# Deferred up-weight split at each feed-forward entry, and interleaved first tiles in the output projection

A Trainium2 kernel in raw Bass, reviewed for correctness before it was run.

## The reference

~~~python
import jax, jax.numpy as jnp
from jax import lax
import numpy as np
D_MODEL = 1024
BATCH = 1
SEQ = 1024
DEPTH = 1
GRID_W = 64
ML_HEADS = 4
ML_DH = 128
ML_WIDTH = ML_HEADS * ML_DH
ML_CHUNK = 64
CONV_W = 5
NA_HEADS = 8
NA_DH = 64
NA_WIDTH = NA_HEADS * NA_DH
NA_KH_MAX = 8
NA_KW = 16
D_MIX = ML_WIDTH + NA_WIDTH
N_GATES = 4 * ML_HEADS
D_IN = 3 * ML_WIDTH + N_GATES + 3 * NA_WIDTH
SPLITS = (ML_WIDTH, 2 * ML_WIDTH, 3 * ML_WIDTH, 3 * ML_WIDTH + N_GATES,
          3 * ML_WIDTH + N_GATES + NA_WIDTH, 3 * ML_WIDTH + N_GATES + 2 * NA_WIDTH)
D_FF = 2816
EPS = 1e-6
kernel_name = "hybrid_mlstm_natten_macaron_encoder"
def rmsnorm(x, g):
    xf = x.astype(jnp.float32)
    y = xf * lax.rsqrt(jnp.mean(xf * xf, axis=-1, keepdims=True) + EPS)
    return (y * g.astype(jnp.float32)).astype(x.dtype)
def swiglu(x, w_gate, w_up, w_down):
    return (jax.nn.silu(x @ w_gate) * (x @ w_up)) @ w_down
def dwconv_centred(u, w, b):
    C = u.shape[-1]
    y = lax.conv_general_dilated(
        u, w[:, None, :].astype(u.dtype), window_strides=(1,),
        padding=[(CONV_W // 2, CONV_W // 2)],
        dimension_numbers=("NWC", "WIO", "NWC"), feature_group_count=C)
    return y + b
def mlstm_chunkwise(q, k, v, log_i, log_f):
    B, H, T, d = q.shape
    L = ML_CHUNK
    NC = T // L
    q = q.astype(jnp.float32).reshape(B, H, NC, L, d)
    k = k.astype(jnp.float32).reshape(B, H, NC, L, d)
    v = v.astype(jnp.float32).reshape(B, H, NC, L, d)
    li = log_i.reshape(B, H, NC, L)
    lf = log_f.reshape(B, H, NC, L)
    b = jnp.cumsum(lf, axis=-1)
    g = b[..., -1]
    a = g[..., None] - b + li
    m_loc = jnp.max(a, axis=-1)
    w = jnp.exp(a - m_loc[..., None])
    C_loc = jnp.einsum('bhnl,bhnld,bhnle->bhnde', w, v, k)
    n_loc = jnp.einsum('bhnl,bhnle->bhne', w, k)
    def step(carry, xs):
        C, n, m = carry
        g_k, ml_k, Cl_k, nl_k = xs
        m_new = jnp.maximum(g_k + m, ml_k)
        s_old = jnp.exp(g_k + m - m_new)
        s_loc = jnp.exp(ml_k - m_new)
        C_new = s_old[..., None, None] * C + s_loc[..., None, None] * Cl_k
        n_new = s_old[..., None] * n + s_loc[..., None] * nl_k
        return (C_new, n_new, m_new), (C, n, m)
    init = (jnp.zeros((B, H, d, d), jnp.float32), jnp.zeros((B, H, d), jnp.float32),
            jnp.zeros((B, H), jnp.float32))
    xs = (jnp.moveaxis(g, 2, 0), jnp.moveaxis(m_loc, 2, 0),
          jnp.moveaxis(C_loc, 2, 0), jnp.moveaxis(n_loc, 2, 0))
    _, (C0, n0, m0) = lax.scan(step, init, xs)
    C0 = jnp.moveaxis(C0, 0, 2)
    n0 = jnp.moveaxis(n0, 0, 2)
    m0 = jnp.moveaxis(m0, 0, 2)
    D = b[..., :, None] - b[..., None, :] + li[..., None, :]
    mask = np.tril(np.ones((L, L), dtype=bool))
    D = jnp.where(mask, D, -jnp.inf)
    inter = b + m0[..., None]
    m_t = jnp.maximum(inter, jnp.max(D, axis=-1))
    s = jnp.einsum('bhnld,bhnsd->bhnls', q, k) * jnp.exp(D - m_t[..., None])
    sc_inter = jnp.exp(inter - m_t)
    num = jnp.einsum('bhnls,bhnsd->bhnld', s, v) + \
        sc_inter[..., None] * jnp.einsum('bhnde,bhnle->bhnld', C0, q)
    den = jnp.sum(s, axis=-1) + sc_inter * jnp.einsum('bhne,bhnle->bhnl', n0, q)
    den = jnp.maximum(jnp.abs(den), jnp.exp(-m_t))
    h = num / den[..., None]
    return h.reshape(B, H, T, d)
def mlstm_mixer(c, v, o, gates, conv_w, conv_b, w_q, w_k, gn):
    B, T, _ = c.shape
    u = jax.nn.silu(dwconv_centred(c, conv_w, conv_b)).reshape(B, T, ML_HEADS, ML_DH)
    q = jnp.einsum('bthd,hde->bhte', u, w_q)
    k = jnp.einsum('bthd,hde->bhte', u, w_k) * (ML_DH ** -0.5)
    vh = v.reshape(B, T, ML_HEADS, ML_DH).transpose(0, 2, 1, 3)
    gt = gates.astype(jnp.float32).reshape(B, T, 2, 2, ML_HEADS).transpose(2, 3, 0, 4, 1)
    log_i = gt[:, 0]
    log_f = jax.nn.log_sigmoid(gt[:, 1])
    flip = lambda a: jnp.flip(a, axis=2)
    h_fwd = mlstm_chunkwise(q, k, vh, log_i[0], log_f[0])
    h_bwd = flip(mlstm_chunkwise(flip(q), flip(k), flip(vh), flip(log_i[1]), flip(log_f[1])))
    hs = (h_fwd + h_bwd).transpose(0, 2, 1, 3)
    hn = rmsnorm(hs, gn).reshape(B, T, ML_WIDTH)
    return (jax.nn.sigmoid(o.astype(jnp.float32)) * hn).astype(c.dtype)
def na_mixer(q, k, v, gq, gk, rpb):
    B, T, _ = q.shape
    rows = T // GRID_W
    kh = min(NA_KH_MAX, rows)
    qh = rmsnorm(q.reshape(B, T, NA_HEADS, NA_DH), gq) * (NA_DH ** -0.5)
    khd = rmsnorm(k.reshape(B, T, NA_HEADS, NA_DH), gk)
    to_grid = lambda a: a.reshape(B, rows, GRID_W, NA_HEADS, NA_DH).transpose(0, 3, 1, 2, 4)
    qg, kg = to_grid(qh), to_grid(khd)
    vg = to_grid(v.reshape(B, T, NA_HEADS, NA_DH))
    col_start = np.clip(np.arange(GRID_W) - NA_KW // 2, 0, GRID_W - NA_KW)
    col_idx = col_start[:, None] + np.arange(NA_KW)[None, :]
    dc_idx = col_idx - np.arange(GRID_W)[:, None] + (NA_KW - 1)
    def row_block(r):
        rs = jnp.clip(r - kh // 2, 0, rows - kh)
        k_rows = lax.dynamic_slice_in_dim(kg, rs, kh, axis=2)
        v_rows = lax.dynamic_slice_in_dim(vg, rs, kh, axis=2)
        k_win = k_rows[:, :, :, col_idx, :]
        v_win = v_rows[:, :, :, col_idx, :]
        q_r = lax.dynamic_index_in_dim(qg, r, axis=2, keepdims=False)
        s = jnp.einsum('bhcd,bhrcwd->bhcrw', q_r, k_win).astype(jnp.float32)
        dr = rs + jnp.arange(kh) - r + (NA_KH_MAX - 1)
        bias = rpb[:, dr][:, :, dc_idx].transpose(0, 2, 1, 3)
        s = s + bias[None].astype(jnp.float32)
        p = jax.nn.softmax(s.reshape(B, NA_HEADS, GRID_W, kh * NA_KW), axis=-1)
        p = p.reshape(B, NA_HEADS, GRID_W, kh, NA_KW).astype(v_win.dtype)
        return jnp.einsum('bhcrw,bhrcwd->bhcd', p, v_win)
    out = lax.map(row_block, jnp.arange(rows))
    return out.transpose(1, 0, 3, 2, 4).reshape(B, T, NA_WIDTH).astype(q.dtype)
def setup_inputs(seed: int = 0) -> dict:
    key = jax.random.key(seed)
    ks = jax.random.split(key, 24)
    nrm = lambda k, shape, s: jax.random.normal(k, shape, jnp.float32) * s
    gain = lambda k, shape: 1.0 + 0.02 * jax.random.normal(k, shape, jnp.float32)
    ig = 0.1 * jax.random.normal(ks[7], (DEPTH, 2, 1, ML_HEADS), jnp.float32)
    fg = jnp.linspace(3.0, 6.0, ML_HEADS, dtype=jnp.float32) + \
        0.1 * jax.random.normal(ks[8], (DEPTH, 2, 1, ML_HEADS), jnp.float32)
    b_gates = jnp.concatenate([ig, fg], axis=2).reshape(DEPTH, N_GATES)
    return {
        "x": nrm(ks[0], (BATCH, SEQ, D_MODEL), 1.0),
        "norm_ffn1": gain(ks[1], (DEPTH, D_MODEL)),
        "w1_gate": nrm(ks[2], (DEPTH, D_MODEL, D_FF), D_MODEL ** -0.5),
        "w1_up": nrm(ks[3], (DEPTH, D_MODEL, D_FF), D_MODEL ** -0.5),
        "w1_down": nrm(ks[4], (DEPTH, D_FF, D_MODEL), D_FF ** -0.5),
        "norm_mix": gain(ks[5], (DEPTH, D_MODEL)),
        "w_in": nrm(ks[6], (DEPTH, D_MODEL, D_IN), D_MODEL ** -0.5),
        "b_gates": b_gates,
        "conv_w": nrm(ks[9], (DEPTH, CONV_W, ML_WIDTH), CONV_W ** -0.5),
        "conv_b": nrm(ks[10], (DEPTH, ML_WIDTH), 0.02),
        "w_q_ml": nrm(ks[11], (DEPTH, ML_HEADS, ML_DH, ML_DH), ML_DH ** -0.5),
        "w_k_ml": nrm(ks[12], (DEPTH, ML_HEADS, ML_DH, ML_DH), ML_DH ** -0.5),
        "gn_ml": gain(ks[13], (DEPTH, ML_HEADS, ML_DH)),
        "gq_na": gain(ks[14], (DEPTH, NA_DH)),
        "gk_na": gain(ks[15], (DEPTH, NA_DH)),
        "rpb": nrm(ks[16], (DEPTH, NA_HEADS, 2 * NA_KH_MAX - 1, 2 * NA_KW - 1), 0.1),
        "w_out": nrm(ks[17], (DEPTH, D_MIX, D_MODEL), D_MIX ** -0.5),
        "norm_ffn2": gain(ks[18], (DEPTH, D_MODEL)),
        "w2_gate": nrm(ks[19], (DEPTH, D_MODEL, D_FF), D_MODEL ** -0.5),
        "w2_up": nrm(ks[20], (DEPTH, D_MODEL, D_FF), D_MODEL ** -0.5),
        "w2_down": nrm(ks[21], (DEPTH, D_FF, D_MODEL), D_FF ** -0.5),
        "norm_final": gain(ks[22], (DEPTH, D_MODEL)),
    }
def reference(x, norm_ffn1, w1_gate, w1_up, w1_down, norm_mix, w_in, b_gates, conv_w,
              conv_b, w_q_ml, w_k_ml, gn_ml, gq_na, gk_na, rpb, w_out, norm_ffn2,
              w2_gate, w2_up, w2_down, norm_final):
    for l in range(DEPTH):
        x = x + 0.5 * swiglu(rmsnorm(x, norm_ffn1[l]), w1_gate[l], w1_up[l], w1_down[l])
        h = rmsnorm(x, norm_mix[l])
        proj = h @ w_in[l]
        c_ml, v_ml, o_ml, g_ml, q_na, k_na, v_na = jnp.split(proj, SPLITS, axis=-1)
        y_ml = mlstm_mixer(c_ml, v_ml, o_ml, g_ml + b_gates[l], conv_w[l], conv_b[l],
                           w_q_ml[l], w_k_ml[l], gn_ml[l])
        y_na = na_mixer(q_na, k_na, v_na, gq_na[l], gk_na[l], rpb[l])
        x = x + jnp.concatenate([y_ml, y_na], axis=-1) @ w_out[l]
        x = x + 0.5 * swiglu(rmsnorm(x, norm_ffn2[l]), w2_gate[l], w2_up[l], w2_down[l])
        x = rmsnorm(x, norm_final[l])
    return x
_drawn_inputs = setup_inputs
def setup_inputs(seed=0):
    import zlib
    import numpy as np
    out = dict(_drawn_inputs(seed))
    spreads = {}
    factors = {'norm_ffn1': 4.553,
     'norm_mix': 2.786,
     'gn_ml': 8.0,
     'gq_na': 8.0,
     'gk_na': 8.0,
     'rpb': 6.412,
     'norm_ffn2': 7.81,
     'norm_final': 2.823}
    for name, (base, spread) in spreads.items():
        noise = np.random.default_rng([zlib.crc32(name.encode()), seed]).standard_normal(out[name].shape)
        drawn = base * np.exp(spread * noise) if base else spread * noise
        out[name] = __import__('jax').numpy.asarray(drawn.astype(out[name].dtype))
    for name, factor in factors.items():
        out[name] = (out[name] * factor).astype(out[name].dtype)
    return out
~~~

## The kernel before

This version passed the check below.

Parts that the change does not touch are left out, as marked.

~~~python
from contextlib import ExitStack
import concourse.bass as bass
from concourse import mybir
F32 = mybir.dt.float32
F32R = mybir.dt.float32r
ALU = mybir.AluOpType
ACT = mybir.ActivationFunctionType
AX = mybir.AxisListType
P = 128
KB = 1024
BANK = 512
EPS = 1e-6
T = 1024
D = 1024
DFF = 2816
TT = T // P
KD = D // P
HALVES = T // BANK
NF = DFF // P
NCH = NF // 2
GRID_W = 64
GRID_H = T // GRID_W
MLH, MLD = 4, 128
MLW = MLH * MLD
TAPS = 5
NAH, NAD = 8, 64
NAW = NAH * NAD
PAIRS = NAH // 2
WIN_H, WIN_W = 8, 16
NDR, NDC = 2 * WIN_H - 1, 2 * WIN_W - 1
NGATE = 4 * MLH
DIN = 3 * MLW + NGATE + 3 * NAW
NC, DIRS = T // P, 2
UD = MLH * NC
U = DIRS * UD
FWD, BWD = slice(0, UD), slice(UD, U)
LOWEST = -3.0e38
WARM_UP = 32
EARLY = 4
NEG = -1.0e30
class Memory:
# ... lines 42 to 45 left out
    def semaphore(self, name):
        self.semaphores.append(self.nc.alloc_semaphore(name))
# ... lines 48 to 54 left out
AT_SMALL = 0
AT_X = 7
AT_H = 39
AT_W = 103
AT_REST = 135
def make_identity(nc, mem):
    ident = mem.at("ident", AT_SMALL, [P, P])
    identity_zeroed = mem.semaphore("identity_zeroed")
    identity_made = mem.semaphore("identity_made")
# ... lines 64 to 75 left out
class Norm:
    def __init__(self, nc, mem, tag, x, gain, ident, banks):
        sem = lambda s: mem.semaphore(f"{tag}_{s}")
# ... lines 79 to 150 left out
        for tile in {4: (0, 1), 5: (2, 3)}.get(t, ()):
            self.scale(dve, tile)
    def vector_before_last(self, dve):
        self.lo_parts(dve, 0)
    def vector_tail(self, dve):
        pass
    def tensor_tail(self, pe, part):
        self.transposes(pe, 0, part)
    def sync_tail(self, sp):
        pass
    def pool_tail(self, pool):
        pass
def start(nc, x, x_dram, ffn, ident, banks):
    warm = ffn.mem.semaphore("warm")
    x_loaded = [ffn.mem.semaphore(f"x_loaded{t}") for t in range(TT)]
    norm = ffn.norm
    with nc.Block() as block:
        @block.sync
        def _(sp):
            for t in range(TT):
                if t == 4:
                    norm.load(sp)
                    ffn.prefetch(sp)
                sp.dma_start(x[:, t, :], x_dram[t * P:(t + 1) * P, :]).then_inc(x_loaded[t], 16)
        @block.scalar
        def _(act):
            load_table(act, ffn.mem, ident, ACT.Sqrt, "sqrt")
            norm.scalar_tail(act, lambda eng, t: eng.wait_ge(x_loaded[t], 16),
                             lambda act: ffn.high_gate_up(act, 0, 0, (0,)))
            ffn.high_gate_up(act, 0, 0, (1,))
        @block.vector
        def _(dve):
            norm.mean(dve, 0)
            for t in range(4):
                norm.scale(dve, t)
            ffn.low_gate_up(dve, 0, 0, (0,))
            norm.vector_before_last(dve)
            ffn.low_gate_up(dve, 0, 0, (1,))
        @block.tensor
        def _(pe):
            for n in range(WARM_UP):
                last = pe.matmul(banks[7][:, 0:P], ident[:], ident[:], start=True, stop=True)
            last.then_inc(warm, 1)
            norm.tensor_tail(pe, 0)
            norm.tensor_tail(pe, 1)
            pe.wait_ge(warm, 1)
    return x_loaded
def split_product(pe, out, w_hi, w_lo, r_hi, r_lo, first, last):
    pe.matmul(out, w_hi, r_hi, start=first, stop=False)
    pe.matmul(out, w_hi, r_lo, start=False, stop=False)
    return pe.matmul(out, w_lo, r_hi, start=False, stop=last)
class FeedForward:
    def __init__(self, nc, mem, tag, x, gain, w_gate, w_up, w_down, ident, banks):
        self.nc, self.mem, self.tag, self.x, self.banks = nc, mem, tag, x, banks
        self.norm = Norm(nc, mem, tag, x, gain, ident, banks)
        self.raw_gate = mem.at(f"{tag}_raw_gate", AT_REST + 32, [P, KD, 2 * P])
        self.raw_up = mem.at(f"{tag}_raw_up", AT_REST + 40, [P, KD, 2 * P])
        self.raw_down = mem.at(f"{tag}_raw_down", AT_REST + 48, [P, 2, D])
        self.gate_v = w_gate.rearrange("o (k p) f -> p (o k) f", p=P)
        self.up_v = w_up.rearrange("o (k p) f -> p (o k) f", p=P)
        self.down_v = w_down.rearrange("o (f p) d -> p (o f) d", p=P)
        self.gate_loaded, self.up_loaded, self.down_loaded = (
            mem.semaphore(f"{tag}_{s}_loaded") for s in ("gate", "up", "down"))
        self.w_hi = mem.at(f"{tag}_w_hi", AT_W, [P, 2, 2, KD, P], F32R)
        self.w_lo = mem.at(f"{tag}_w_lo", AT_W + 16, [P, 2, 2, KD, P], F32R)
        self.gate_up_hi = mem.semaphore(f"{tag}_gate_up_hi")
        self.gate_up_split = mem.semaphore(f"{tag}_gate_up_split")
    def load_gate_up(self, sp, c):
        cols = bass.ds(c * (2 * P), 2 * P)
        sp.dma_start(self.raw_gate[:], self.gate_v[:, :, cols]).then_inc(self.gate_loaded, 16)
        sp.dma_start(self.raw_up[:], self.up_v[:, :, cols]).then_inc(self.up_loaded, 16)
    def load_down(self, sp, c):
        sp.dma_start(self.raw_down[:], self.down_v[:, bass.ds(c * 2, 2), :]).then_inc(self.down_loaded, 16)
    def prefetch(self, sp):
        self.load_gate_up(sp, 0)
        self.load_down(sp, 0)
    def high_gate_up(self, a, j, k, which=(0, 1)):
        for m in which:
            raw, loaded = ((self.raw_gate, self.gate_loaded), (self.raw_up, self.up_loaded))[m]
            a.wait_ge(loaded, (j - k) * 8 + 16)
            a.activation(self.w_hi[:, k, m], raw[:, :, k * P:(k + 1) * P], ACT.Copy).then_inc(self.gate_up_hi, 1)
    def low_gate_up(self, dve, j, k, which=(0, 1)):
        for m in which:
            raw = (self.raw_gate, self.raw_up)[m]
            dve.wait_ge(self.gate_up_hi, j * 2 + (m + 1))
            low = dve.tensor_tensor(self.w_lo[:, k, m], raw[:, :, k * P:(k + 1) * P], self.w_hi[:, k, m].bitcast(F32),
                                    ALU.subtract)
        if 1 in which:
            low.then_inc(self.gate_up_split, 1)
    def scalar_head(self, a):
        self.high_gate_up(a, 0, 0)
    def vector_head(self, dve):
        self.low_gate_up(dve, 0, 0)
    def run(self, x_here, x_scratch, next_phase):
        feed_forward(self, x_here, x_scratch, next_phase)
        return self.stored
def feed_forward(ffn, x_here, x_scratch, next_phase):
    follower = next_phase.norm
    nc, mem, tag, x, banks, norm = ffn.nc, ffn.mem, ffn.tag, ffn.x, ffn.banks, ffn.norm
    raw_gate, raw_up, raw_down = ffn.raw_gate, ffn.raw_up, ffn.raw_down
    down_loaded, w_hi, w_lo, gate_up_split = ffn.down_loaded, ffn.w_hi, ffn.w_lo, ffn.gate_up_split
    sem = lambda s: mem.semaphore(f"{tag}_{s}")
    act_hi = mem.at(f"{tag}_act_hi", AT_REST, [P, 4, T], F32R)
    act_lo = mem.at(f"{tag}_act_lo", AT_REST + 16, [P, 4, T], F32R)
    down_hi = mem.at(f"{tag}_down_hi", AT_REST + 56, [P, 2, D], F32R)
    down_lo = mem.at(f"{tag}_down_lo", AT_REST + 64, [P, 2, D], F32R)
    last_down_hi = mem.at(f"{tag}_last_down_hi", AT_REST + 32, [P, 2, D], F32R)
    last_down_lo = mem.at(f"{tag}_last_down_lo", AT_REST + 40, [P, 2, D], F32R)
    silu = mem.at(f"{tag}_silu", AT_SMALL + 1, [P, BANK])
    act = mem.at(f"{tag}_act", AT_SMALL + 3, [P, BANK])
    down_hi_ready = sem("down_hi_ready")
    down_split = sem("down_split")
    gate_up_done = sem("gate_up_done")
    silu_ready = sem("silu_ready")
    act_ready = sem("act_ready")
    act_hi_ready = sem("act_hi_ready")
    act_split = sem("act_split")
    down_done = sem("down_done")
    added = sem("added")
    stored = ffn.stored = sem("stored")
    OUT = TT * HALVES
    def chunks(eng, step):
# ... lines 273 to 277 left out
    LAST = OUT * (NCH - 1)
    x_added = lambda eng, t: eng.wait_ge(added, LAST + HALVES * (t + 1))
    with nc.Block() as block:
        @block.sync
        def _(sp):
            def step(c, parity, first):
                sp.wait_ge(gate_up_split, 2 * c)
                ffn.load_gate_up(sp, c)
                sp.wait_ge(down_split, c)
                ffn.load_down(sp, c)
            chunks(sp, step)
            sp.wait_ge(down_split, NCH)
# ... lines 290 to 292 left out
            if x_scratch is not None:
                for t in range(TT):
                    x_added(sp, t)
                    sp.dma_start(x_scratch[t * P:(t + 1) * P, :], x[:, t, :]).then_inc(stored, 16)
            follower.sync_tail(sp)
        @block.gpsimd
        def _(pool):
            follower.pool_tail(pool)
        @block.scalar
        def _(a):
            def split_gate_up(j, k, chunk_done):
                a.wait_ge(gate_up_done, chunk_done)
                ffn.high_gate_up(a, j, k)
            def activate(j, slot):
                for half in range(HALVES):
                    n = j * 2 + half
                    a.wait_ge(gate_up_done, n + 1)
                    if not (isinstance(n, int) and n < 1):
                        a.wait_ge(act_ready, n)
                    a.activation(silu[:], banks[half][:], ACT.Silu).then_inc(silu_ready, 1)
                    a.wait_ge(act_ready, n + 1)
                    a.activation(act_hi[:, slot, half * BANK:(half + 1) * BANK], act[:], ACT.Copy)\
                     .then_inc(act_hi_ready, 1)
            def split_down(c, first, hi):
                if not first:
                    a.wait_ge(down_done, c * OUT)
                a.wait_ge(down_loaded, c * 16 + 16)
                a.activation(hi[:], raw_down[:], ACT.Copy).then_inc(down_hi_ready, 1)
            norm.squares(a, 1, x_here)
            ffn.high_gate_up(a, 1, 1)
            norm.hi_parts(a, 1)
            activate(0, 0)
            def step(c, parity, first):
                split_gate_up(c * 2, 0, c * 4 - 2)
                activate(c * 2 - 1, 2 * (1 - parity) + 1)
                split_down(c - 1, first, down_hi)
                split_gate_up(c * 2 + 1, 1, c * 4)
                activate(c * 2, 2 * parity)
            chunks(a, step)
            a.wait_ge(gate_up_split, NF)
            split_down(NCH - 1, True, last_down_hi)
            activate(NF - 1, (NF - 1) % 4)
            follower.scalar_tail(a, x_added, next_phase.scalar_head)
        @block.vector
        def _(dve):
            def activate(j, slot):
                for half in range(HALVES):
                    n = j * 2 + half
                    cols = slice(half * BANK, (half + 1) * BANK)
                    dve.wait_ge(silu_ready, n + 1)
                    if not (isinstance(n, int) and n < 1):
                        dve.wait_ge(act_split, n)
                    dve.tensor_tensor(act[:], silu[:], banks[2 + half][:], ALU.mult).then_inc(act_ready, 1)
                    dve.wait_ge(act_hi_ready, n + 1)
                    dve.tensor_tensor(act_lo[:, slot, cols], act[:], act_hi[:, slot, cols].bitcast(F32),
                                      ALU.subtract).then_inc(act_split, 1)
            def add(c, follower=None):
                for k in range(OUT):
                    t, half = divmod(k, HALVES)
                    part = x[:, t, half * BANK:(half + 1) * BANK]
                    if follower and k == OUT - 2:
                        follower.vector_before_last(dve)
                    dve.wait_ge(down_done, c * OUT + (k + 1))
                    dve.scalar_tensor_tensor(out=part, in0=banks[4 + k % 4][:], scalar=0.5, in1=part,
                                             op0=ALU.mult, op1=ALU.add).then_inc(added, 1)
                    if follower and half and t >= 4:
                        follower.vector_after_tile(dve, t)
                        if t == TT - 2:
                            next_phase.vector_head(dve)
            def split_down(c, hi, lo):
                dve.wait_ge(down_hi_ready, c + 1)
                dve.tensor_tensor(lo[:], raw_down[:], hi[:].bitcast(F32), ALU.subtract).then_inc(down_split, 1)
            norm.mean(dve, 1)
            for t in range(4, TT):
                norm.scale(dve, t)
            ffn.low_gate_up(dve, 1, 1)
            norm.lo_parts(dve, 1)
            activate(0, 0)
            def step(c, parity, first):
                ffn.low_gate_up(dve, c * 2, 0)
                activate(c * 2 - 1, 2 * (1 - parity) + 1)
                if not first:
                    add(c - 2)
                split_down(c - 1, down_hi, down_lo)
                ffn.low_gate_up(dve, c * 2 + 1, 1)
                activate(c * 2, 2 * parity)
            chunks(dve, step)
            split_down(NCH - 1, last_down_hi, last_down_lo)
            activate(NF - 1, (NF - 1) % 4)
            add(NCH - 2)
            add(NCH - 1, follower)
            follower.vector_tail(dve)
        @block.tensor
        def _(pe):
            def gate_up(j, k, first):
                pe.wait_ge(gate_up_split, j + 1)
                for half in range(HALVES):
                    cols = slice(half * BANK, (half + 1) * BANK)
                    if first and half:
                        pe.wait_ge(norm.lo_ready, HALVES * KD)
                    if not first:
                        pe.wait_ge(act_ready, j * 2 + (half - 1))
                    for m in range(2):
                        for kd in range(KD):
                            if first and half == 0 and m == 1 and kd in (3, 6):
                                norm.transposes(pe, 1, kd // 4)
                            last = split_product(pe, banks[2 * m + half][:], w_hi[:, k, m, kd], w_lo[:, k, m, kd],
                                                 norm.h_hi[:, kd, cols], norm.h_lo[:, kd, cols],
                                                 kd == 0, kd == KD - 1)
                    last.then_inc(gate_up_done, 1)
            def down(c, parity, first, hi, lo, follower=None):
                pe.wait_ge(act_split, c * 4 + 4)
                pe.wait_ge(down_split, c + 1)
                for k in range(OUT):
                    t, half = divmod(k, HALVES)
                    if follower and k >= OUT - 2:
                        follower.tensor_tail(pe, k - (OUT - 2))
                    if not (first and k < 4):
                        pe.wait_ge(added, c * OUT + (k - 3))
                    for f in range(2):
                        rows = act_hi[:, 2 * parity + f, t * P:(t + 1) * P], act_lo[:, 2 * parity + f, t * P:(t + 1) * P]
                        cols = slice(half * BANK, (half + 1) * BANK)
                        last = split_product(pe, banks[4 + k % 4][:], *rows, hi[:, f, cols], lo[:, f, cols],
                                             f == 0, f == 1)
                    last.then_inc(down_done, 1)
            pe.wait_ge(norm.lo_ready, KD)
            gate_up(0, 0, True)
            gate_up(1, 1, False)
            def step(c, parity, first):
                gate_up(c * 2, 0, False)
                gate_up(c * 2 + 1, 1, False)
                down(c - 1, 1 - parity, first, down_hi, down_lo)
            chunks(pe, step)
            down(NCH - 1, (NCH - 1) % 2, False, last_down_hi, last_down_lo, follower)
class Projected:
    def __init__(self, nc, mem):
# ... lines 429 to 436 left out
        self.w_qk_loaded = mem.semaphore("w_qk_loaded")
        dram = lambda name, shape: nc.dram_tensor(name, shape, F32, kind="Internal").ap()
# ... lines 439 to 448 left out
class UnitVectors:
    def __init__(self, mem):
# ... lines 451 to 458 left out
        sem = lambda s: mem.semaphore(f"ml_{s}")
# ... lines 460 to 548 left out
class Projection:
    def __init__(self, nc, mem, x, gain, w_in, ident, banks):
# ... lines 551 to 554 left out
        self.gates_loaded = mem.semaphore("proj_gates_loaded")
        self.raw_loaded = [mem.semaphore(f"proj_raw_loaded{k}") for k in range(KD)]
        self.w_hi = mem.at("proj_w_hi", AT_W, [P, KD, BANK], F32R)
        self.w_lo = mem.at("proj_w_lo", AT_W + 16, [P, KD, BANK], F32R)
        self.hi_ready = mem.semaphore("proj_hi_ready")
        self.w_split = mem.semaphore("proj_w_split")
# ... lines 561 to 565 left out
    def raw_of(self, s):
        return self.raw_gates if s == 1 else self.raw
    def high_part(self, a, s, kd, width):
        if s == 1:
            a.wait_ge(self.gates_loaded, 16)
        else:
            a.wait_ge(self.raw_loaded[kd], 16 * max(s, 1))
        a.activation(self.w_hi[:, kd, 0:width], self.raw_of(s)[:, kd, 0:width], ACT.Copy).then_inc(self.hi_ready, 1)
# ... lines 574 to 577 left out
    def scalar_head(self, a):
        for kd in range(KD):
            self.high_part(a, 0, kd, BANK)
    def vector_head(self, dve):
        for kd in range(KD // 2):
            self.low_part(dve, 0, kd, BANK)
# ... lines 584 to 586 left out
def project(nc, mem, projection, x_stored, b_gates, conv_w, conv_b, w_q, w_k, gq, gk, rpb, ident, banks):
    sem = lambda s: mem.semaphore(f"proj_{s}")
# ... lines 589 to 604 left out
    C_IN, GATES, Q_NA, K_NA, V_NA, O_ML, V_ML = range(7)
# ... lines 606 to 608 left out
    piece_used = sem("piece_used")
    tile_done = sem("tile_done")
    read_out = [sem("even_read"), sem("odd_read")]
    odd_sigmoid = sem("odd_sigmoid")
# ... lines 613 to 621 left out
    MT = 8
    first_tile = lambda s: 0 if s == C_IN else 8 if s == GATES else 10 + MT * (s - 2)
    reads_through = lambda s, t: (t // 2 if s == C_IN else 4 if s == GATES else 5 + 4 * (s - 2) + t // 2) + 1
    def wait_read(eng, s, t):
        eng.wait_ge(read_out[t % 2], reads_through(s, t))
# ... lines 627 to 635 left out
    def source(s, t):
        b = banks[t if s == C_IN else t % 4][:]
        return b.rearrange("p (h d) -> p h d", h=MLH) if s == V_ML else b
    def wait_destination(eng, s, t):
        if s == K_NA:
# ... lines 641 to 643 left out
        elif s in (V_NA, O_ML):
            eng.wait_ge(stage_stored[t % 4], 16 * (t // 4 if s == V_NA else 2 + t // 4))
        elif s == V_ML and t < 2:
            eng.wait_ge(turned, 16)
            eng.wait_ge(u_ready, MLH)
    with nc.Block() as block:
        @block.sync
        def _(sp):
# ... lines 652 to 661 left out
            for s in range(Q_NA, len(slabs)):
                split_before = KD * (0 if s == Q_NA else s - 1)
                for kd in range(KD):
                    sp.wait_ge(w_split, split_before + kd + 1)
# ... lines 666 to 675 left out
        def _(pool):
# ... lines 677 to 698 left out
            for s, dram in ((V_NA, out.v_dram), (O_ML, out.o_dram)):
                for t in range(TT):
                    if s == O_ML and t % 2:
                        pool.wait_ge(odd_sigmoid, t // 2 + 1)
                    else:
                        wait_read(pool, s, t)
                    pool.dma_start(dram[t * P:(t + 1) * P, :], stage[0][:, t % 4, :]).then_inc(stage_stored[t % 4], 16)
# ... lines 706 to 716 left out
        def _(a):
            def split(s):
                for kd in range(KD):
                    if kd < KD - 1:
                        a.wait_ge(piece_used, (KD - 1) * (s - 1) + kd + 1)
                    else:
                        a.wait_ge(tile_done, first_tile(s))
                    projection.high_part(a, s, kd, slabs[s][1])
            def read(s, t, func=ACT.Copy):
                a.wait_ge(tile_done, first_tile(s) + t + 1)
                wait_destination(a, s, t)
                a.activation(destination(s, t), source(s, t), func).then_inc(read_out[t % 2], 1)
# ... lines 729 to 738 left out
            def read_turned(batch):
                w, half = divmod(batch, 2)
                a.wait_ge(gain_scaled, 1)
                for pair in range(PAIRS):
                    a.wait_ge(turned, 4 * batch + pair + 1)
                    to, turn = (out.q_t, out.k_t)[w][:, pair, half * BANK:(half + 1) * BANK], banks[4 + pair][:]
                    if w == 0:
                        to = to.rearrange("d (r q) -> d r q", q=GRID_W)
                        turn = turn.rearrange("d (r q) -> d r q", q=GRID_W)[:, :, ::-1]
                    a.activation(to, turn, ACT.Copy, scale=(gains[:, 1:2] if w else gain_q[:])).then_inc(qk_ready, 1)
            def silu(h):
                a.wait_ge(conv_ready, h + 1)
# ... lines 751 to 759 left out
            split(Q_NA)
            a.wait_ge(tile_done, first_tile(GATES) + 1)
            a.wait_ge(bias_loaded, 16)
            a.activation(out.gates[:, 0:BANK], banks[4][0:NGATE, :], ACT.Identity, bias=bias[:]).then_inc(read_out[0], 1)
# ... lines 764 to 792 left out
            for t in range(MT):
                if t % 2 == 0:
                    if t == MT - 2:
                        split(V_ML)
                    read(O_ML, t, ACT.Sigmoid)
                else:
                    wait_read(a, O_ML, t)
                    a.activation(stage[0][:, t % 4], stage[0][:, t % 4], ACT.Sigmoid).then_inc(odd_sigmoid, 1)
# ... lines 801 to 805 left out
        def _(dve):
# ... lines 807 to 809 left out
            def read(s, t):
                dve.wait_ge(tile_done, first_tile(s) + t + 1)
                wait_destination(dve, s, t)
                dve.tensor_copy(destination(s, t), source(s, t)).then_inc(read_out[t % 2], 1)
# ... lines 814 to 851 left out
            split(Q_NA)
            dve.wait_ge(tile_done, first_tile(GATES) + 2)
            dve.wait_ge(bias_loaded, 16)
            dve.tensor_scalar(out.gates[:, BANK:T], banks[5][0:NGATE, :], bias[:], None, ALU.add).then_inc(read_out[1], 1)
# ... lines 856 to 897 left out
        def _(pe):
            cols = [slice(half * BANK, (half + 1) * BANK) for half in range(HALVES)]
            pe.wait_ge(norm.lo_ready, KD)
            for t in range(MT):
# ... lines 902 to 904 left out
                for kd in range(KD):
# ... lines 906 to 912 left out
                    if t == MT - 1 and kd < KD - 1:
                        last.then_inc(piece_used, 1)
                last.then_inc(tile_done, 1)
            for half in range(HALVES):
                wait_read(pe, C_IN, 4 + half)
                for kd in range(KD):
# ... lines 919 to 923 left out
                    if half and kd < KD - 1:
                        last.then_inc(piece_used, 1)
                last.then_inc(tile_done, 1)
            def token_slab(n, after):
                for t in range(TT):
                    pe.wait_ge(read_out[t % 2], n * 4 + (t // 2 + 4))
                    for kd in range(KD):
# ... lines 931 to 935 left out
                        if t == TT - 1 and kd < KD - 1:
                            last.then_inc(piece_used, 1)
                    last.then_inc(tile_done, 1)
                    if t in after:
                        after[t]()
# ... lines 941 to 965 left out
def attend(nc, mem, pr, bias, window, head_norm, ident, banks, prefetch):
    sem = lambda s: mem.semaphore(f"na_{s}")
# ... lines 968 to 996 left out
    R = GRID_H
    GROUPS = R // 4
# ... lines 999 to 1023 left out
    with nc.Block() as block:
# ... lines 1025 to 1040 left out
        def _(pool):
            def pair(p, first):
                for r in range(EARLY if first else 0, R):
                    pool.wait_ge(scores_ready, p * R + (r - 3))
                    pr.copy_queries(pool, p, r, diag_ready)
                    if r == (13 if first else 2):
                        pool.wait_ge(diag_ready, p * (2 * R) + (2 * (r - EARLY) + 2))
                        if first:
# ... lines 1049 to 1129 left out
        def _(pe):
# ... lines 1131 to 1146 left out
            def values(p, r, first, last):
# ... lines 1148 to 1153 left out
                if r % 4 == 0 and not (first and g < 2):
                    pe.wait_ge(out_read, p * (2 * GROUPS) + 2 * (g - 1))
                tile = row_start[r] // 2 + (TT if row_start[r] % 2 else 0)
                for j in range(4):
                    done = pe.matmul(banks[6 + g % 2][:, (r % 4) * P:(r % 4 + 1) * P], v_pair[:, tile + j],
# ... lines 1159 to 1163 left out
def mlstm(nc, mem, pr, ident, banks):
    sem = lambda s: mem.semaphore(f"ml_{s}")
    SCALE = MLD ** -0.5
# ... lines 1167 to 1188 left out
    diag_zeroed, diag_early = mem.semaphore("na_diag_zeroed"), mem.semaphore("na_diag_early")
    bias_loaded = mem.semaphore("na_bias_loaded")
# ... lines 1191 to 1194 left out
    updated, den_step, h_added = sem("updated"), sem("den_step"), sem("h_added")
    def steps(eng, step):
        step(0, True, False)
        with eng.Fori(1, NC - 1) as i:
            step(i, False, False)
        step(NC - 1, False, True)
    chunk = lambda i, d: i * -1 + (NC - 1) if d else i
    following = lambda i, d: (i + d, 1 - d)
    units_of = lambda cols, c, d: cols[:, d * UD:(d + 1) * UD].rearrange("p (h c) -> p h c", h=MLH)[:, :, c]
    head_bank = lambda d, h: banks[2 + 2 * d + h // 2][:, (h % 2) * (MLD + 1):(h % 2 + 1) * (MLD + 1)]
    update_bank = lambda h: banks[6 + h // 2][:, (h % 2) * (MLD + 1):(h % 2 + 1) * (MLD + 1)]
    with nc.Block() as block:
# ... lines 1207 to 1222 left out
        def _(pool):
# ... lines 1224 to 1255 left out
            def step(i, first, last_step):
                for d in range(DIRS):
# ... lines 1258 to 1269 left out
                    if not last_step:
                        mask_m(i + 1, d, False)
            steps(pool, step)
            for slot in range(4):
                pool.memset(pr.q_diag[:, slot], 0.0).then_inc(diag_zeroed, 1)
# ... lines 1275 to 1279 left out
        def _(a):
# ... lines 1281 to 1292 left out
            def step(i, first, last_step):
                for d in range(DIRS):
# ... lines 1295 to 1306 left out
                    if not first:
# ... lines 1308 to 1312 left out
                        last.then_inc(carry_ready, 1)
            steps(a, step)
        @block.vector
        def _(dve):
# ... lines 1317 to 1362 left out
            def step(i, first, last_step):
                for d in range(DIRS):
                    if not (last_step and d):
                        weigh(*following(i, d), first and d == 0)
                    absorb(i, d, last_step)
            steps(dve, step)
        @block.tensor
        def _(pe):
# ... lines 1371 to 1416 left out
            def step(i, first, last_step):
                for d in range(DIRS):
                    if not (last_step and d):
                        scores(*following(i, d), first and d == 0)
                    sums(i, d, first, last_step)
            steps(pe, step)
    return hs, bias, window
class HeadNorm:
    def __init__(self, nc, mem, hs, o_dram, gn):
# ... lines 1426 to 1432 left out
        sem = lambda s: mem.semaphore(f"ml_{s}")
# ... lines 1434 to 1466 left out
class MixOut:
    def __init__(self, nc, mem, w_out):
        self.raw = [mem.at(f"out_raw{s}", AT_REST + at, [P, KD, BANK]) for s, at in enumerate((32, 0))]
        self.w_v = w_out.rearrange("o (k p) (s c) -> p (o k) s c", p=P, s=HALVES)
        self.raw_loaded = [mem.semaphore(f"out_raw_loaded{s}") for s in range(HALVES)]
# ... lines 1472 to 1476 left out
def mix_out(nc, mem, mix, x, x_scratch, y_ml, y_na, ident, banks, ffn):
    sem = lambda s: mem.semaphore(f"out_{s}")
    follower, raw, raw_loaded = ffn.norm, mix.raw, mix.raw_loaded
    y_hi = mem.at("out_y_hi", AT_H, [P, MLH, T], F32R)
    y_lo = mem.at("out_y_lo", AT_H + 32, [P, MLH, T], F32R)
    y_rows = lambda kd, rows: [y[:, kd % MLH, rows] for y in ((y_hi, y_lo) if kd < MLH else y_na)]
    w_hi = mem.at("out_w_hi", AT_W, [P, KD, BANK], F32R)
    w_lo = mem.at("out_w_lo", AT_W + 16, [P, KD, BANK], F32R)
# ... lines 1485 to 1488 left out
    y_hi_ready, y_split = sem("y_hi_ready"), sem("y_split")
    tile_done, added = sem("tile_done"), sem("added")
    ORDER = [*range(MLH, KD), *range(MLH)]
    with nc.Block() as block:
        @block.sync
        def _(sp):
# ... lines 1495 to 1499 left out
            follower.load(sp)
            ffn.prefetch(sp)
        bank_of = lambda n: banks[4 + n % 4][:]
        y_cols = lambda n: slice(n // MLH * BANK, (n // MLH + 1) * BANK)
        @block.scalar
        def _(a):
            def split(s, steps):
                for k in steps:
                    if s and k < KD - 1:
                        a.wait_ge(piece_used, k + 1)
                    elif s:
                        a.wait_ge(tile_done, TT)
                    a.wait_ge(raw_loaded[s], 16 * KD)
                    kd = k if s else ORDER[k]
                    a.activation(w_hi[:, kd], raw[s][:, kd], ACT.Copy).then_inc(hi_ready, 1)
            def y_parts(half):
# ... lines 1516 to 1525 left out
            a.wait_ge(piece_used, KD - 1 + 4)
            ffn.scalar_head(a)
        @block.vector
        def _(dve):
            def split(s, steps):
                for k in steps:
                    dve.wait_ge(hi_ready, KD * s + k + 1)
                    kd = k if s else ORDER[k]
                    dve.tensor_tensor(w_lo[:, kd], raw[s][:, kd], w_hi[:, kd].bitcast(F32), ALU.subtract)\
                       .then_inc(w_split, 1)
# ... lines 1536 to 1542 left out
            split(0, range(4, KD))
            y_parts(1)
            for s in range(HALVES):
                for t in range(TT):
                    if s == 0 and t == TT - 1:
                        split(1, range(KD))
                    part = x[:, t, s * BANK:(s + 1) * BANK]
                    if s == 0:
                        dve.wait_ge(x_loaded[t], 16)
                    if s and t == TT - 1:
                        follower.vector_before_last(dve)
                    dve.wait_ge(tile_done, TT * s + t + 1)
                    dve.tensor_tensor(part, banks[t][:], part, ALU.add).then_inc(added, 1)
                    if s and t >= 4:
                        follower.vector_after_tile(dve, t)
            ffn.vector_head(dve)
        @block.tensor
        def _(pe):
            def transposes(half):
                for h in range(MLH):
                    n = half * MLH + h
                    if n >= 4:
                        pe.wait_ge(y_split, n - 3)
                    for j in range(4):
                        last = pe.transpose(bank_of(n)[:, j * P:(j + 1) * P], y_ml[:, 4 * half + j, h], ident[:])
                    last.then_inc(transposed, 1)
            transposes(0)
            for s in range(HALVES):
                for t in range(TT):
                    if s:
                        pe.wait_ge(added, t + 1)
                    elif t == 2:
                        transposes(1)
                    elif t == 4:
                        pe.wait_ge(y_split, HALVES * MLH)
                    for k in range(KD):
                        if s and t == TT - 1 and k in (0, 4):
                            if k == 0:
                                pe.wait_ge(added, TT + 4)
                            follower.tensor_tail(pe, k // 4)
                        kd = ORDER[k] if s == 0 and t == 0 else k
                        if t == 0:
                            pe.wait_ge(w_split, KD * s + k + 1)
                            if s == 0 and kd < MLH:
                                pe.wait_ge(y_split, kd + 1)
                        rows = slice(t * P, (t + 1) * P)
                        last = split_product(pe, banks[t][:], *y_rows(kd, rows),
                                             w_hi[:, kd], w_lo[:, kd], k == 0, k == KD - 1)
                        if t == TT - 1 and k < KD - 1:
                            last.then_inc(piece_used, 1)
                    last.then_inc(tile_done, 1)
class FinalNorm:
    GROUPS = ((0, 4), (4, 7), (7, 8))
    def __init__(self, nc, mem, x, gain, out):
        self.x, self.gain, self.out = x, gain, out
        self.norm = self
        self.g = mem.at("final_g", AT_H, [P, D])
        self.result = mem.at("final_result", AT_H + 8, [P, TT, D])
        self.sumsq, self.meansq, self.root, self.rstd = (
            mem.at(f"final_{n}", AT_SMALL + 0.5 + 0.0625 * i, [P, TT]) for i, n in enumerate("sumsq meansq root rstd".split()))
        self.scaled = mem.at("final_scaled", AT_H + 40, [P, 4, D])
        (self.scaled_ready, self.early_ready) = (mem.semaphore(f"final_{s}") for s in ("scaled_ready", "early_ready"))
        (self.gain_loaded, self.squared, self.mean_ready, self.root_ready, self.rstd_ready, self.result_ready,
         self.stored) = (mem.semaphore(f"final_{s}") for s in
                         "gain_loaded squared mean_ready root_ready rstd_ready result_ready stored".split())
    def load(self, sp):
        sp.dma_start(self.g[:], self.gain.rearrange("o d -> (o d)").partition_broadcast(P)).then_inc(self.gain_loaded, 16)
    def sync_tail(self, sp):
        for t in range(TT):
            if t < 4:
                sp.wait_ge(self.early_ready, t + 1)
            else:
                sp.wait_ge(self.result_ready, t - 3)
            sp.dma_start(self.out[t * P:(t + 1) * P, :], self.result[:, t]).then_inc(self.stored, 16)
        sp.wait_ge(self.stored, 16 * TT)
    def scalar_tail(self, act, x_here, between):
        for n, (first, end) in enumerate(self.GROUPS):
            for t in range(first, end):
                x_here(act, t)
# ... lines 1622 to 1662 left out
    def scalar_head(self, act):
        pass
    def vector_head(self, dve):
        pass
def hybrid_mlstm_natten_macaron_encoder_kernel(
# ... lines 1668 to 1670 left out
    banks = [nc.alloc_psum_tensor(f"bank{k}", [P, BANK], F32) for k in range(8)]
    x_scratch = nc.dram_tensor("x_scratch", [T, D], F32, kind="Internal").ap()
# ... lines 1673 to 1688 left out
_INS = ["x", "norm_ffn1", "w1_gate", "w1_up", "w1_down", "norm_mix", "w_in", "b_gates", "conv_w", "conv_b", "w_q_ml",
        "w_k_ml", "gn_ml", "gq_na", "gk_na", "rpb", "w_out", "norm_ffn2", "w2_gate", "w2_up", "w2_down", "norm_final"]
_OUTS = [((1, T, D), "float32")]
def kernel(**inputs):
# ... lines 1693 to 1698 left out
    for name in _INS:
        a = _np.ascontiguousarray(inputs[name])
        arrays[f"in_{name}_dram"] = a
        args.append(nc.dram_tensor(f"in_{name}_dram", a.shape, _mybir.dt.from_np(a.dtype), kind="ExternalInput").ap())
    for i, (shape, dtype) in enumerate(_OUTS):
        dt = _mybir.dt.from_np(_np.dtype(dtype))
        args.append(nc.dram_tensor(f"out_{i}_dram", shape, dt, kind="ExternalOutput").ap())
# ... lines 1706 to 1709 left out
~~~

## The change

The change shortens the hand-over into each feed-forward phase. Only the gate half of the first weight chunk is split into high and low parts in the preceding block; the up half is split at the head of `feed_forward`, and the tensor engine waits for it only before its first up product. In `mix_out` the first two token tiles are interleaved by contraction halves, so tile 1 can use the attention half of the weights while the mLSTM half and the transposed `y` are still being prepared.

~~~diff
--- before.py
+++ after.py
@@ -175,18 +175,16 @@
         @block.scalar
         def _(act):
             load_table(act, ffn.mem, ident, ACT.Sqrt, "sqrt")
             norm.scalar_tail(act, lambda eng, t: eng.wait_ge(x_loaded[t], 16),
-                             lambda act: ffn.high_gate_up(act, 0, 0, (0,)))
-            ffn.high_gate_up(act, 0, 0, (1,))
+                             ffn.scalar_head)
         @block.vector
         def _(dve):
             norm.mean(dve, 0)
             for t in range(4):
                 norm.scale(dve, t)
-            ffn.low_gate_up(dve, 0, 0, (0,))
+            ffn.vector_head(dve)
             norm.vector_before_last(dve)
-            ffn.low_gate_up(dve, 0, 0, (1,))
         @block.tensor
         def _(pe):
             for n in range(WARM_UP):
                 last = pe.matmul(banks[7][:, 0:P], ident[:], ident[:], start=True, stop=True)
@@ -237,11 +235,11 @@
                                     ALU.subtract)
         if 1 in which:
             low.then_inc(self.gate_up_split, 1)
     def scalar_head(self, a):
-        self.high_gate_up(a, 0, 0)
+        self.high_gate_up(a, 0, 0, (0,))
     def vector_head(self, dve):
-        self.low_gate_up(dve, 0, 0)
+        self.low_gate_up(dve, 0, 0, (0,))
     def run(self, x_here, x_scratch, next_phase):
         feed_forward(self, x_here, x_scratch, next_phase)
         return self.stored
 def feed_forward(ffn, x_here, x_scratch, next_phase):
@@ -317,8 +315,9 @@
                 if not first:
                     a.wait_ge(down_done, c * OUT)
                 a.wait_ge(down_loaded, c * 16 + 16)
                 a.activation(hi[:], raw_down[:], ACT.Copy).then_inc(down_hi_ready, 1)
+            ffn.high_gate_up(a, 0, 0, (1,))
             norm.squares(a, 1, x_here)
             ffn.high_gate_up(a, 1, 1)
             norm.hi_parts(a, 1)
             activate(0, 0)
@@ -361,8 +360,9 @@
                             next_phase.vector_head(dve)
             def split_down(c, hi, lo):
                 dve.wait_ge(down_hi_ready, c + 1)
                 dve.tensor_tensor(lo[:], raw_down[:], hi[:].bitcast(F32), ALU.subtract).then_inc(down_split, 1)
+            ffn.low_gate_up(dve, 0, 0, (1,))
             norm.mean(dve, 1)
             for t in range(4, TT):
                 norm.scale(dve, t)
             ffn.low_gate_up(dve, 1, 1)
@@ -384,16 +384,19 @@
             follower.vector_tail(dve)
         @block.tensor
         def _(pe):
             def gate_up(j, k, first):
-                pe.wait_ge(gate_up_split, j + 1)
+                if not first:
+                    pe.wait_ge(gate_up_split, j + 1)
                 for half in range(HALVES):
                     cols = slice(half * BANK, (half + 1) * BANK)
                     if first and half:
                         pe.wait_ge(norm.lo_ready, HALVES * KD)
                     if not first:
                         pe.wait_ge(act_ready, j * 2 + (half - 1))
                     for m in range(2):
+                        if first and m:
+                            pe.wait_ge(gate_up_split, 1)
                         for kd in range(KD):
                             if first and half == 0 and m == 1 and kd in (3, 6):
                                 norm.transposes(pe, 1, kd // 4)
                             last = split_product(pe, banks[2 * m + half][:], w_hi[:, k, m, kd], w_lo[:, k, m, kd],
@@ -1567,21 +1570,23 @@
                         last = pe.transpose(bank_of(n)[:, j * P:(j + 1) * P], y_ml[:, 4 * half + j, h], ident[:])
                     last.then_inc(transposed, 1)
             transposes(0)
             for s in range(HALVES):
-                for t in range(TT):
+                halves = [(0, range(4)), (1, range(4)), (0, range(4, KD)), (1, range(4, KD))]
+                for t, steps in [*(halves if s == 0 else [(0, range(KD)), (1, range(KD))]),
+                                 *((t, range(KD)) for t in range(2, TT))]:
                     if s:
                         pe.wait_ge(added, t + 1)
                     elif t == 2:
                         transposes(1)
                     elif t == 4:
                         pe.wait_ge(y_split, HALVES * MLH)
-                    for k in range(KD):
+                    for k in steps:
                         if s and t == TT - 1 and k in (0, 4):
                             if k == 0:
                                 pe.wait_ge(added, TT + 4)
                             follower.tensor_tail(pe, k // 4)
-                        kd = ORDER[k] if s == 0 and t == 0 else k
+                        kd = ORDER[k] if s == 0 and t < 2 else k
                         if t == 0:
                             pe.wait_ge(w_split, KD * s + k + 1)
                             if s == 0 and kd < MLH:
                                 pe.wait_ge(y_split, kd + 1)
@@ -1589,9 +1594,10 @@
                         last = split_product(pe, banks[t][:], *y_rows(kd, rows),
                                              w_hi[:, kd], w_lo[:, kd], k == 0, k == KD - 1)
                         if t == TT - 1 and k < KD - 1:
                             last.then_inc(piece_used, 1)
-                    last.then_inc(tile_done, 1)
+                    if k == KD - 1:
+                        last.then_inc(tile_done, 1)
 class FinalNorm:
     GROUPS = ((0, 4), (4, 7), (7, 8))
     def __init__(self, nc, mem, x, gain, out):
         self.x, self.gain, self.out = x, gain, out
~~~

## The check

The check is the build for the chip, then a run in the instruction-level simulator with its race detector on. The run must end, and the outputs must be finite and agree with the reference within bounds. The ways it can end:

A. it passes
B. a data race: two accesses to the same memory (SBUF, PSUM or DRAM) that nothing orders, a PSUM bank conflict among them
C. a semaphore race: a wait that different increments can meet, or an increment or clear that is not ordered with a wait and can change what the wait sees
D. deadlock or hang: instructions wait on each other for ever, whether the build finds the cycle, the simulator stops, or the run times out
E. NaN or inf turns up in an output or on the way
F. wrong values: finite, but they differ from the reference by more than the check allows
G. a read of memory that was never written or still holds another tile's data, or an access out of bounds
H. the build refuses the kernel: no space, an operand or instruction that the hardware rules do not allow, or a check of the builder such as low-precision accumulation
I. the chip stops the program with an error

## The review, before the run

**Gate weights read without a semaphore (least trusted).** `gate_up(0, 0, True)` no longer waits for `gate_up_split` before `m == 0`. It reads `w_hi[:, 0, 0]` (ACT) and `w_lo[:, 0, 0]` (DVE), both written in the preceding block.
- After `start`, DVE runs `ffn.vector_head(dve)` before `norm.vector_before_last(dve)`, which performs `lo_parts(dve, 0)`. PE waits `norm.lo_ready >= KD`, so DVE program order covers `w_lo`. DVE's wait on `gate_up_hi` covers `w_hi`.
- After `mix_out`, `ffn.vector_head(dve)` follows the whole add loop, so `lo_ready` does not cover it. Only the end of the Block orders the write before PE's read.
- The passing kernel already appears to lean on that edge. `transposes(0)` in `mix_out` reads `y_ml` and overwrites banks 6 and 7 with no wait, although attention's last value groups sat in those banks and were read after PE's last matmul there. Part of `attend` is not shown, so some doubt stays.

**Up weights.** ACT issues `ffn.high_gate_up(a, 0, 0, (1,))` first in the new block and DVE issues `low_gate_up(dve, 0, 0, (1,))` first. PE waits `gate_up_split >= 1` under `if first and m`, ahead of the first up product in either half.

**Counts.**
- `gate_up_hi` goes 1 (gate 0, earlier block), 2 (up 0), 3 and 4 (chunk 1). DVE waits `j * 2 + (m + 1)`, which is 1, 2, 3, 4.
- `gate_up_split` rises only when `1 in which`, so it is still one per chunk. SP's `2 * c` wait still protects the raw buffers.
- `up_loaded >= 16` is now waited after the block boundary, as `down_loaded` already was.

**Deadlock at feed-forward entry.** The up split needs only the DMA and ACT, never PE. PE's `transposes(pe, 1, ...)` come after the split wait, and the split does not depend on them.

**Buffer reuse.** `raw_up` was already live through this stretch, because its second column half is split after `norm.scale`. The `w_hi[:, 0, 1]` area was also live then, so no norm scratch can sit on it. In `mix_out`, `piece_used >= KD - 1 + 4` frees weight pieces 0 to 3; the gate part now overwrites only pieces 0 and 1, and the rest is written later still. The next rewrite of `w_hi[:, 0]` waits `gate_up_done >= 2`.

**`mix_out` interleave.** For `s == 0` the order is tile 0 k 0–3, tile 1 k 0–3, tile 0 k 4–7, tile 1 k 4–7, then tiles 2–7.
- The two open accumulation groups are in banks 0 and 1. Per the Trainium skill's PSUM page, a start flag clears written bits only in its own 2 KiB bank, so neither group disturbs the other. `start` occurs at `k == 0` and `stop` at `k == 7`, once per bank.
- Only tile 0 waits on `w_split`. Tile 1's k 0–3 follow tile 0's waits 1–4, and its k 4–7 follow waits 5–8 and `y_split` 1–4. `kd = ORDER[k] if s == 0 and t < 2` matches the order in which the pieces are split.
- Tile 1's rows 128–255 lie in token half 0, which `y_split >= 4` covers.
- `tile_done` fires only when `k == KD - 1`: tile 0, then tile 1, then the rest, 8 per `s` in the old order. DVE's `TT * s + t + 1` still names the right tile.
- `transposes(1)` runs once at `t == 2`, and the `y_split` wait at `t == 4` is unchanged. For `s == 1` each tile appears once with all eight steps, so `added` and the tail calls are unchanged.
- `piece_used` is touched only at `t == 7`, whose order is the same.
- `y_parts(1)` waits on `transposes(1)`, which follows tiles 0 and 1. Those need only `w_split` 8 and `y_split` 4, both produced before `y_parts(1)`.

**Shapes and numerics.** No shape or dtype changes. Tile 1 sums its first slab in another order, which is a rounding effect only.

Chances: A 88, B 6, C 1, D 2, E 0.5, F 1, G 0.5, H 1, I 0.

Forecast: A

## The result

The version passed the check.

## Which parts matter

Each of these was run through the same check:

- the change without its part at lines 179 to 180 (from `lambda act: ffn.high_gate_up(act, 0, 0, (0,)))`) of the kernel before: failed with a data race ("RaceCondition: Single-core race (core 0) / READ(ffn1_w_hi_86) without proper synchronization with prior op WRITE(ffn1_w_hi_86) which is Activation instruction #17, but this READ is only synchronized with Activation instructions through #16. / Prior Instruction I-367 : ACT Activation wait:S[ffn1_up_loaded]>=16 out=[dt.float32r@ffn1_w_hi_86_set+1024:[[4096, 128], [1, 1024]]] in=[dt.float32@ffn1_raw_up_84_set:[[2048, 128], [256, 8], [1, 128]], 0, 1, 0] func=ActivationFunctionType.Copy  update:S[ffn1_gate_up_hi]++1")
- the change without its part at lines 388 to 396 (from `pe.wait_ge(gate_up_split, j + 1)`) of the kernel before: passed the check
- the change without its part at lines 1583 to 1593 (from `kd = ORDER[k] if s == 0 and t == 0 else k`) of the kernel before: failed with a data race ("RaceCondition: Single-core race (core 0) / READ(out_w_hi_8559) without proper synchronization with prior op WRITE(out_w_hi_8559) which is Activation instruction #657, but this READ is only synchronized with Activation instructions through #652. / Prior Instruction I-8605 : ACT Activation wait:S[out_raw_loaded0]>=128 out=[dt.float32r@out_w_hi_8559_set:[[4096, 128], [1, 512]]] in=[dt.float32@out_raw0_6223_set:[[4096, 128], [1, 512]], 0, 1, 0] func=ActivationFunctionType.Copy  update:S[out_hi_ready]++1")

## Why

**Gate weights read without their own wait.** In `gate_up(0, 0, True)` the wait now reads `if not first: pe.wait_ge(gate_up_split, j + 1)`, so the gate products use `w_hi[:, 0, 0]` and `w_lo[:, 0, 0]` with no semaphore wait of their own.

- After `start`, DVE runs `ffn.vector_head(dve)` before `norm.vector_before_last(dve)`. PE's `pe.wait_ge(norm.lo_ready, KD)` therefore follows the `w_lo` write in DVE order. DVE's wait on `gate_up_hi` brings ACT's write with it.
- After `mix_out`, `ffn.vector_head(dve)` comes after the whole add loop, so `lo_ready` does not cover it. Among the lines shown, only the end of the Block stands between that write and PE's read. The pass under the race detector fits this; no run isolates it.

**Up weights.** ACT and DVE now make the up half at the head of `feed_forward`, and PE waits at `if first and m: pe.wait_ge(gate_up_split, 1)`. With that part left out, PE waits before the gate products instead, and the check also passed. Moving the wait is therefore not needed for correctness. That run also shows that the up split does not depend on any gate product.

**One producer per half.** The counts of `gate_up_hi` are 1 for gate 0 in the earlier block, 2 for up 0, then 3 and 4 for `j = 1`, which match the waits `j * 2 + (m + 1)`.

With the part at lines 179 to 180 left out, ACT makes the up half in `start` and again in `feed_forward`. DVE's wait for 2 is then met by the first copy, and nothing orders the second write with DVE's read. The race message fits: the write is at `ffn1_w_hi_86_set+1024`, and 1024 is `KD * P`, the start of the up half of slot 0. The message does not name the reader; that it is DVE's `low_gate_up` is an inference from the counts. Both copies of this half write the same values. The extra increment also puts the later waits one short: the wait for 3 is met by the second up copy, before the high part of gate 1 is written. What the outputs would be was not run.

**Interleaved tiles in `mix_out`.** `ORDER` is 4, 5, 6, 7, 0, 1, 2, 3. Only tile 0 executes `pe.wait_ge(w_split, KD * s + k + 1)`. Tile 1's steps 0 to 3 follow waits for 1 to 4, so they may touch only pieces 4 to 7. The line `kd = ORDER[k] if s == 0 and t < 2 else k` keeps them there. Steps 4 to 7 follow tile 0's waits for 5 to 8 and for `y_split` 1 to 4. Tile 1's rows, 128 to 255, lie in the first token half.

With the part at lines 1583 to 1593 left out, tile 1 takes piece 0 at its first step. The tool reported the write of `out_w_hi` with no offset, which is piece 0, as not synchronised with the read. That piece is the fifth to be split.

The same left-out part also holds `if k == KD - 1:` before the `tile_done` increment. Without that line, `tile_done` would rise on half-summed tiles, and DVE could add a bank too early. The run stopped on the weight race and does not test that line alone.

**Open sums.** Tiles 0 and 1 are open together in banks 0 and 1. By the Trainium skill's PSUM page, a starting matmul clears written bits only in its own bank, so neither sum disturbs the other.

**Not settled.** The Block end as the ordering edge after `mix_out`, and the `tile_done` guard by itself, were not run separately. Whether the change saves time is not shown.

## On a chip

The simulator pass shows neither the time saved nor the rounding of the chip's own arithmetic; nothing shown covers a chip run. The entry from `mix_out` leans on the Block end to order DVE's `w_lo` write before PE's read, which rests on the code and the simulator's race detector only. The skill's PSUM page says that two engines accessing one bank and quadrant at once raise an error and can corrupt data, but the pass points to none.

## The review in hindsight

The forecast was right. The step that decided it was treating the two entries to `feed_forward` separately. After `start`, DVE's order and `lo_ready` cover the gate weights; after `mix_out`, "Only the end of the Block orders the write before PE's read." The review then looked for an older reliance on the same edge in the version that passed.

Its counts match the runs. It listed `gate_up_hi` as 1, 2, 3, 4, and the run with an extra up copy in `start` raced on exactly that half. It said `kd = ORDER[k] if s == 0 and t < 2` matches the split order, and the run without that part raced on piece 0. Its remark that the up split needs "only the DMA and ACT, never PE" fits the run with the earlier wait, which passed.

No real flaw stands out.

## What to carry to other kernels

When work moves from one block to the next, check that the old copy is gone. In the run with both copies, the counts let the reader's wait be met by the first write, with nothing ordering the second. When a loop that waits only on its first trip is interleaved with another trip, check that the second trip touches only the pieces already waited for, in the order they are produced. When a wait is moved later, list each read it used to cover and name what orders that read now, entry by entry.
